# A change to a kernel

A Trainium2 kernel in raw Bass. Each change is traced through the code before it is run; then its result is given, and at the end why.

## The inputs

From the reference program:

~~~python
D_MODEL = 1024
BATCH = 1
SEQ = 4096
DEPTH = 1
DEC_BATCH = 1
DEC_SEQ = 64
PAST_LEN = 4096
CHUNK = 64
RET_HEADS = 4
RET_DK = D_MODEL // 8
RET_DV = D_MODEL // 8
RET_WIDTH = RET_HEADS * RET_DV
ATT_HEAD_DIM = 64
ATT_Q_HEADS = (D_MODEL // 2) // ATT_HEAD_DIM
ATT_KV_HEADS = 2
ATT_GROUP = ATT_Q_HEADS // ATT_KV_HEADS
ATT_WIDTH = ATT_Q_HEADS * ATT_HEAD_DIM
WINDOW = 128
MIX_WIDTH = RET_WIDTH + ATT_WIDTH
IN_WIDTH = (2 * RET_HEADS * RET_DK + RET_HEADS * RET_DV + RET_WIDTH
            + ATT_WIDTH + 2 * ATT_KV_HEADS * ATT_HEAD_DIM + ATT_WIDTH)
ROPE_BASE = 10000.0
NORM_EPS = 1e-6
GN_EPS = 1e-5
kernel_name = "hymba_retention_swa_sink_stream_step"
_drawn_inputs = setup_inputs
def setup_inputs(seed: int = 0) -> dict:
    key = jax.random.key(seed)
    ks = jax.random.split(key, 16)
    f = jnp.float32
    D = D_MODEL
    x_prompt = jax.random.normal(ks[0], (BATCH, SEQ, D), f)
    x_sample = jax.random.normal(ks[1], (DEC_BATCH, DEC_SEQ, D), f)
    c_prompt = jax.random.normal(ks[2], (BATCH, D), f)
    c_sample = jax.random.normal(ks[3], (DEC_BATCH, D), f)
    state_ret = 0.5 * jax.random.normal(ks[4], (DEPTH, DEC_BATCH, RET_HEADS, RET_DK, RET_DV), f)
    cache_k = jax.random.normal(ks[5], (DEPTH, DEC_BATCH, WINDOW, ATT_KV_HEADS, ATT_HEAD_DIM), f)
    cache_v = jax.random.normal(ks[6], (DEPTH, DEC_BATCH, WINDOW, ATT_KV_HEADS, ATT_HEAD_DIM), f)
    norm_g = 1.0 + 0.02 * jax.random.normal(ks[7], (DEPTH, D), f)
    w_ada = 0.5 * jax.random.normal(ks[8], (DEPTH, D, 3 * D), f) * D ** -0.5
    b_ada = 0.01 * jax.random.normal(ks[9], (DEPTH, 3 * D), f)
    w_in = jax.random.normal(ks[10], (DEPTH, D, IN_WIDTH), f) * D ** -0.5
    sink = 0.5 * jax.random.normal(ks[11], (DEPTH, ATT_Q_HEADS), f)
    w_out = jax.random.normal(ks[12], (DEPTH, MIX_WIDTH, D), f) * MIX_WIDTH ** -0.5
    final_g = 1.0 + 0.02 * jax.random.normal(ks[13], (D,), f)
    return {"x_prompt": x_prompt, "x_sample": x_sample, "c_prompt": c_prompt, "c_sample": c_sample,
            "state_ret": state_ret, "cache_k": cache_k, "cache_v": cache_v,
            "norm_g": norm_g, "w_ada": w_ada, "b_ada": b_ada, "w_in": w_in, "sink": sink,
            "w_out": w_out, "final_g": final_g}
def setup_inputs(seed=0):
    import zlib
    import numpy as np
    out = dict(_drawn_inputs(seed))
    spreads = {}
    factors = {'sink': 38.765, 'final_g': 7.524}
    for name, (base, spread) in spreads.items():
        noise = np.random.default_rng([zlib.crc32(name.encode()), seed]).standard_normal(out[name].shape)
        drawn = base * np.exp(spread * noise) if base else spread * noise
        out[name] = __import__('jax').numpy.asarray(drawn.astype(out[name].dtype))
    for name, factor in factors.items():
        out[name] = (out[name] * factor).astype(out[name].dtype)
    return out
~~~

## The kernel

This version passes the check below. Parts that the changes do not touch are left out, as marked.

~~~python
import itertools
from contextlib import ExitStack
import concourse.bass as bass
from concourse import mybir
F32 = mybir.dt.float32
F32R = mybir.dt.float32r
ALU = mybir.AluOpType
ACT = mybir.ActivationFunctionType
P = 128
D = 1024
KC = D // P
SEQ = 4096
NT = SEQ // P
SAMPLE = NT
HALF = P // 2
COLS = 512
RH = 4
DK = 128
HD = 64
# ... lines 20 to 22 left out
KV = 256
# ... lines 24 to 28 left out
def build_program(nc, x_prompt, x_sample, c_prompt, c_sample, state_ret, cache_k, cache_v, norm_g, w_ada,
# ... lines 30 to 34 left out
    with ctx:
# ... lines 36 to 55 left out
        zero = small[:, 25:26]
# ... lines 57 to 98 left out
        aqk_row = sb("aqk_row", [P, 4, 160])
        aqk_f = sb("aqk_f", [P, 4, 5, 32])
        aq_h = sb("aq_h", [P, 4, P], F32R)
        aq_l = sb("aq_l", [P, 4, P], F32R)
        ak_h = sb("ak_h", [P, 3, P], F32R)
        ak_l = sb("ak_l", [P, 3, P], F32R)
        v_rows = [sb(f"v_row{u}", [P, P]) for u in range(2)]
        v_prev = sb("v_prev", [P, P])
        a_gates = [sb(f"a_gate{u}", [P, COLS]) for u in range(2)]
        g_t = sb("g_t", [P, 4, 4, 32])
        yr_in = sb("yr_in", [P, COLS])
        yr_f = sb("yr_f", [P, 4, P])
        o_part = yr_f[:, :, :].rearrange("p k r -> p (k r)")
        yh = sb("yh", [P, KC, P], F32R)
        yl = sb("yl", [P, KC, P], F32R)
        out_gate = sb("out_gate", [P, D])
# ... lines 115 to 118 left out
        old_keys_t = old_k[:, 1]
        tiny_b = sb("tiny_b", [P, 80])
        neg_sink = tiny_b[:, 0:8]
# ... lines 122 to 124 left out
        sums = tiny_b[:, 32:56].rearrange("p (n s) -> p n s", s=3)
        den = tiny_b[:, 56:64]
        rden = tiny_b[:, 64:72]
        sinks = tiny_b[:, 72:80]
        xts = [xt0, xt1]
# ... lines 130 to 132 left out
        bank = [ctx.enter_context(nc.psum_tensor(f"bank{i}", [P, COLS], F32)) for i in range(8)]
# ... lines 134 to 136 left out
        qv_b, kg_b, out0_b, out1_b = bank[0:4]
# ... lines 138 to 140 left out
        c_tanh, c_ready, const_set, ada_used, mod_rows_out, mod_transposed, mod_ready = (
            sem(n) for n in ("c_tanh", "c_ready", "const_set", "ada_used", "mod_rows_out",
                             "mod_transposed", "mod_ready"))
        w_hi_done, w_lo_done, gate_rows, gate_stored, b_rows_loaded = (
            sem(n) for n in ("w_hi_done", "w_lo_done", "gate_rows", "gate_stored", "b_rows_loaded"))
# ... lines 146 to 159 left out
        fixed_loaded, out_tab_loaded, last_yr_loaded, hb_loaded, yr_loaded, cache_loaded, newer_loaded, older_v_loaded, kv_out = (
            sem(n) for n in ("fixed_loaded", "out_tab_loaded", "last_yr_loaded", "hb_loaded", "yr_loaded", "cache_loaded", "newer_loaded",
                             "older_v_loaded", "kv_out"))
        xb_loaded = [sem(f"xb{u}_loaded") for u in range(2)]
        y_stored = [sem(f"y{u}_stored") for u in range(2)]
        b_set, b_split, bh_hi, zb_ready = (sem(n) for n in ("b_set", "b_split", "bh_hi", "zb_ready"))
        kv_done, aq_done, qk_turned, qk_hi, qk_lo, v_shifted, old_turned = (
            sem(n) for n in ("kv_done", "aq_done", "qk_turned", "qk_hi", "qk_lo", "v_shifted", "old_turned"))
        aqk_stored, aqk_loaded, g_stored, g_loaded = (
            sem(n) for n in ("aqk_stored", "aqk_loaded", "g_stored", "g_loaded"))
        p_stored = [sem(f"p{half}_stored") for half in range(2)]
        p_loaded = [sem(f"p{half}_loaded") for half in range(2)]
        sb_ready, max_done, bias_done, sarg_done, exp_done, pt_done, pv_ready = (
            sem(n) for n in ("sb_ready", "max_done", "bias_done", "sarg_done", "exp_done", "pt_done", "pv_ready"))
        ag_tanh, ag_done, den_done, rden_done, gate_scaled, gate_turned, ya_done, ya_hi, ya_lo = (
            sem(n) for n in ("ag_tanh", "ag_done", "den_done", "rden_done", "gate_scaled", "gate_turned", "ya_done",
                             "ya_hi", "ya_lo"))
# ... lines 177 to 180 left out
        yr_hi, yr_split, o0_ready, o1_ready, o0_read, o1_read, x0_added, x1_added = (
            sem(n) for n in ("yr_hi", "yr_split", "o0_ready", "o1_ready", "o0_read", "o1_read", "x0_added", "x1_added"))
# ... lines 183 to 185 left out
        def wait(eng, s, value):
            if not (isinstance(value, int) and value <= 0):
                eng.wait_ge(s, value)
# ... lines 189 to 192 left out
        def heads(ap, n=RH):
            return ap.rearrange("p (h d) -> p h d", h=n)
# ... lines 195 to 215 left out
        split_pieces = [n for n, p in enumerate(pieces) if p[0] in ("w", "kv")]
# ... lines 217 to 258 left out
        def phase_tiles(eng, slot, last, lead=1):
# ... lines 260 to 266 left out
        def key_rows(rows):
            return aqk_row[rows, :, P:P + 32]
        def by_blocks(ap):
            return ap.rearrange("p (j e c) -> p e j c", j=4, e=2)
        def blocked(ap):
            return ap.rearrange("p (e j c) -> p e j c", e=2, j=4)
        def h_of(i, t):
            return (yh, yl) if static(i) and t == 1 else (hh0, hl0)
        def y_of(i, t):
            return (hh0, hl0) if static(i) and t == SAMPLE else (yh, yl)
        def key_slots(ak, u):
            return ak[:, 0:3:2, :] if u else ak[:, 1:2, :]
        def window(ak, rows, u, c):
            first = P * u + HALF * c
            return ak[rows, :, :].rearrange("p s r -> p (s r)")[:, first:first + 3 * HALF]
        def pair_of(aq, half):
            return aq[:, 2 * half:2 * half + 2, :].rearrange("p c (t l r) -> p (c t) l r", t=2, l=2)
        def quarter(cols, b):
            return cols[32 * b:32 * (b + 1)]
# ... lines 286 to 295 stand in the diff
            return static(i) and t in (0, SAMPLE)
        @block.sync
        def _(sp):
# ... lines 299 to 405 left out
            def aqk_out(i, u):
                t = 2 * i + u
                wait(sp, kv_done, t + 1)
                wait(sp, aq_done, t + 1)
                if static(i) and t == SAMPLE:
                    sp.wait_ge(newer_loaded, 32)
                store_blocks(aqk_dram[t], aqk_row, aqk_stored)
                if static(i) and t in (NT - 1, SAMPLE):
                    k_new, v_new = (k_prompt, v_prompt) if t == NT - 1 else (k_sample, v_sample)
                    sp.dma_start(k_new.rearrange("p (b c) -> p b c", b=4), key_rows(slice(0, P))).then_inc(kv_out, 16)
                    sp.dma_start(v_new, v_rows[u][:, :]).then_inc(kv_out, 16)
            def aqk_in(i, u):
                t = 2 * i + u
                wait(sp, aqk_stored, 4 * 16 * (t + 1))
                if static(i) and t in (NT - 1, SAMPLE):
                    sp.wait_ge(kv_out, 32 * (t - NT + 2))
                sp.dma_start(aqk_row[:, :, :].rearrange("p b n -> p (b n)"), aqk_dram[t]).then_inc(aqk_loaded, 16)
# ... lines 423 to 433 left out
            sp.dma_start(out_gate[:, :], gate_dram[0:1, :].partition_broadcast(P)).then_inc(out_tab_loaded, 16)
            sp.dma_start(fin_g[:, :], final_g.partition_broadcast(P)).then_inc(out_tab_loaded, 16)
            load_blocks(yr_in, yr_dram[0], yr_loaded)
            def slot_b(i, u):
                t = 2 * i + u
# ... lines 439 to 444 stand in the diff
                if static(i) and t == SAMPLE:
                    sp.wait_ge(qk_turned, t)
                    sp.dma_start(key_rows(slice(0, HALF)), cache_k[HALF:P, :].rearrange("p (b c) -> p b c", b=4)
                                 ).then_inc(newer_loaded, 16)
                    sp.wait_ge(v_shifted, t - 1)
                    sp.dma_start(v_rows[u][0:HALF, :], cache_v[HALF:P, :]).then_inc(newer_loaded, 16)
                if static(i) and t == SAMPLE + 1:
# ... lines 452 to 469 stand in the diff
                    sp.dma_start(out_gate[:, :], gate_dram[1:2, :].partition_broadcast(P)).then_inc(out_tab_loaded, 16)
                if not static(i) or t >= 3:
                    wait(sp, fin_done, t - 2)
                    if static(i) and t - 3 == SAMPLE:
                        sp.dma_start(y_sample, xts[1 - u][HALF:P, :]).then_inc(y_stored[1 - u], 16)
# ... lines 475 to 504 left out
        def _(pool):
# ... lines 506 to 539 left out
            def slot_b(i, u):
                t = 2 * i + u
                if not static(i) or t >= 3:
# ... lines 543 to 546 left out
                    nc.gpsimd.tensor_tensor(meansq, meansq, norm_eps, ALU.add).then_inc(fmean_done, 1)
                    wait(pool, fmean_done, t - 2)
                    nc.gpsimd.tensor_tensor(rstd, meansq, neg_half[:, 0:1], ALU.pow).then_inc(frstd_done, 1)
                if static(i) and t == SAMPLE + 1:
                    pool.wait_ge(y_stored[0], 16 * (NT // 2))
# ... lines 552 to 558 stand in the diff
        def _(act):
            act.wait_ge(c_loaded, 48)
            nc.scalar.activation(c_th, c_in, ACT.Tanh, scale=0.5).then_inc(c_tanh, 1)
# ... lines 562 to 568 left out
            def modulate(i, u, sample=False, chunks=range(KC)):
# ... lines 570 to 579 left out
                for k in chunks:
# ... lines 581 to 585 left out
                    last = nc.scalar.activation(hf[:, k, lo:P], src, ACT.Identity, bias=h_shift[:, k, c:c + 1],
                                                scale=h_scale[:, k, c:c + 1])
                last.then_inc(h_done, 1)
            def split_hb(i, u):
                t = 2 * i + u
                wait(act, hb_loaded, 16 * (t + 1))
                if static(i) and t == 0:
                    act.wait_ge(za_ready, 4 * (SAMPLE + 1))
# ... lines 594 to 600 stand in the diff
                front = not static(i) or t <= SAMPLE
                back = not static(i) or t >= 1
# ... lines 603 to 642 left out
            def softmax(i, u, half):
# ... lines 644 to 648 left out
                for g in range(2):
                    scores_g = s_banks[2 * half + g]
                    for c in range(2):
                        m = 4 * half + 2 * g + c
                        whole, part = 2 * c * P, P + c * HALF
                        nc.scalar.activation(p_out[:, :, g, 2 * c, :],
                                             scores_g[:, whole:whole + P].rearrange("p (b c) -> p b c", b=4), ACT.Exp,
                                             bias=s_bias[:, m:m + 1], scale=SCORE_SCALE, accum_out=sums[:, m, 0:1])
                        nc.scalar.activation(p_out[:, 2 * c:2 * c + 2, g, 1, :],
                                             scores_g[:, part:part + HALF].rearrange("p (b c) -> p b c", b=2), ACT.Exp,
                                             bias=s_bias[:, m:m + 1], scale=SCORE_SCALE, accum_out=sums[:, m, 1:2])
# ... lines 660 to 684 stand in the diff
                    wait(act, x0_added, t - 2)
                    wait(act, fsum_done, t - 3)
                    nc.scalar.activation(squares[:, 0:COLS], xr[:, 0:COLS], ACT.Square, scale=D ** -0.5, accum_out=ssq[:, 0:1]).then_inc(fsq0_done, 1)
                    wait(act, x1_added, t - 2)
                    wait(act, fsq0_done, t - 2)
                    nc.scalar.activation(squares[:, COLS:D], xr[:, COLS:D], ACT.Square, scale=D ** -0.5, accum_out=ssq[:, 1:2]).then_inc(fsq_done, 1)
                if ending:
                    softmax(*prev, 0)
                    softmax(*prev, 1)
# ... lines 694 to 741 stand in the diff
            V = nc.vector
            dve.wait_ge(c_tanh, 1)
# ... lines 744 to 765 left out
            def split_hb(i, u):
                t = 2 * i + u
                wait(dve, bh_hi, t + 1)
                V.tensor_tensor(h_of(i, t)[1][:, :, :], hf[:, :, :], h_of(i, t)[0][:, :, :].bitcast(F32),
                                ALU.subtract).then_inc(b_split, 1)
# ... lines 771 to 780 left out
            def slot(i, u):
                t = 2 * i + u
                front = not static(i) or t <= SAMPLE
                back = not static(i) or t >= 1
# ... lines 785 to 810 left out
                if back:
# ... lines 812 to 820 left out
                    for h in range(RH):
                        cols = slice(h * DK, (h + 1) * DK)
# ... lines 823 to 910 left out
            front = slice(0, KC // 2)
# ... lines 912 to 915 left out
            back = slice(KC // 2, KC)
# ... lines 917 to 927 left out
            def row_max(i, u, half):
# ... lines 929 to 949 left out
            def turn_p(i, u, half):
                t = 2 * i + u
                wait(dve, p_loaded[half], 16 * (t + 1))
                wait(dve, pv_ready, t)
                V.transpose(s_row[:, half].rearrange("p b n -> p (b n)"),
                            p_in[:, half].rearrange("p b n -> p (b n)")).then_inc(pt_done, 1)
            def split_yr(i, u):
# ... lines 957 to 971 left out
                y_hi, y_lo = y_of(i, t)
                if static(i) and t in (0, SAMPLE):
                    dve.wait_ge(zb_ready, 3 * 2 if t == 0 else 3 * (SAMPLE + 1))
                else:
                    wait(dve, o1_ready, t)
# ... lines 977 to 982 stand in the diff
                mid = not static(i) or 1 <= t <= SAMPLE + 1
# ... lines 984 to 1015 stand in the diff
                    wait(dve, frstd_done, t - 2)
                    V.scalar_tensor_tensor(xts[1 - u][:, :], xts[1 - u][:, :], rstd, fin_g[:, :], ALU.mult, ALU.mult).then_inc(fin_done, 1)
# ... lines 1018 to 1047 stand in the diff
                    split_hb(*nxt)
                if mid:
                    turn_p(*prev, 1)
                if static(i) and t == 0:
                    for n in range(B_OUT_LATE, len(pieces)):
                        split_lo(dve, n)
                if static(i) and t == NT - 1:
# ... lines 1055 to 1104 stand in the diff
            mm = nc.tensor.matmul
            def dense(out, xh, xl, weights, part=(0, 1, 2), chunks=range(KC), first=True, last=True):
                w_hi, w_lo = weights
                passes = [(xh, w_hi), (xh, w_lo), (xl, w_hi)]
                for n in part:
                    a, b = passes[n]
                    for k in chunks:
                        ins = mm(out, a[:, k, :], b[:, k, :], start=first and n == part[0] and k == chunks[0],
                                 stop=last and n == part[-1] and k == chunks[-1])
                return ins
            def group(g):
                return wh[:, g], wl[:, g]
# ... lines 1117 to 1136 left out
            def dense_first(out, g):
# ... lines 1138 to 1154 left out
                pe.wait_ge(w_lo_done, 2 * g + 2)
                return dense(out, hh0, hl0, group(g), part=(1,), first=False)
            def dense_kv(i, u):
                t = 2 * i + u
                wait(pe, b_split, t + 1)
# ... lines 1160 to 1165 stand in the diff
            def slot(i, u):
                t = 2 * i + u
                front = not static(i) or t <= SAMPLE
                back = not static(i) or t >= 1
                first = static(i) and t == 0
# ... lines 1171 to 1227 left out
                if front:
                    wait(pe, zk_read, t + 1)
                    early, late = ((0, 2), (1,)) if first else ((0, 1), (2,))
# ... lines 1231 to 1253 left out
            def scores(i, u):
                t = 2 * i + u
                if static(i) and t == 0:
                    pe.wait_ge(b_set, 2)
                wait(pe, qk_hi, t + 1)
                wait(pe, qk_lo, t + 1)
                for half in range(2):
                    wait(pe, exp_done, 2 * (t - 1) + half + 1)
                    for c in range(2):
                        for n, (q, k) in enumerate(((aq_h, ak_h), (aq_h, ak_l), (aq_l, ak_h))):
                            for g in range(2):
                                rows = slice(g * HD, (g + 1) * HD)
                                last = mm(s_banks[2 * half + g][:, c * 3 * HALF:(c + 1) * 3 * HALF],
                                          q[rows, 2 * half + c, :],
                                          window(k, rows, u, c), start=n == 0, stop=n == 2, tile_position=(g * HD, 0))
                    last.then_inc(sb_ready, 1)
            def weigh(i, u):
                t = 2 * i + u
                if static(i) and t == SAMPLE:
                    pe.wait_ge(older_v_loaded, 32)
                    pe.wait_ge(newer_loaded, 32)
                else:
                    wait(pe, v_shifted, t)
                wait(pe, kv_done, t + 1)
# ... lines 1278 to 1286 stand in the diff
                           tile_position=(0, g * HD))
                for g in range(2):
# ... lines 1289 to 1322 stand in the diff
                        wait(pe, ya_hi, t - 1)
                        wait(pe, ya_lo, t - 1)
                        wait(pe, o0_read, t - 2)
                        dense(out0_b[:, :], *y, group(2)).then_inc(o0_ready, 1)
                        wait(pe, o1_read, t - 2)
# ... lines 1328 to 1333 left out
                    else:
                        wait(pe, o0_read, t - 2)
                        dense(out0_b[:, :], *y, group(2), chunks=range(4), last=False)
                        wait(pe, o1_read, t - 2)
                        dense(out1_b[:, :], *y, group(3), chunks=range(4), last=False)
                        wait(pe, ya_hi, t - 1)
# ... lines 1340 to 1346 stand in the diff
                    weigh(*prev)
            phase_tiles(pe, slot_b, SAMPLE + 2, lead=2)
def tables():
# ... lines 1350 to 1396 left out
~~~

## The check

Each version is built for the chip and then run in the instruction-level simulator with its race detector on. The run must end, and the outputs must be finite and agree with the reference within bounds. A version can fail by a data race, a semaphore race, a deadlock, NaN or inf, wrong values, a read of memory that it has not written, or a refusal by the build. The simulator fills memory that was never written with NaN and refuses most reads of bytes that still belong to an earlier tile.

## Change 1, to the kernel above

~~~diff
--- before.py
+++ after.py
@@ -286,10 +286,12 @@
         def queries_f(half):
             return aqk_f[:, :, 2 * half:2 * half + 2, :]
         def weighed(i, t, c):
-            second = kg_b if static(i) and t >= NT - 1 else out0_b
+            second = kg_b if static(i) and (t == 0 or t >= NT - 1) else out0_b
             return (second if c else qv_b)[:, 0:KV]
+        def v_of(i, u):
+            return old_keys_t if static(i) and i == 0 and u == 0 else v_rows[u]
         def ag_bank(i, t):
-            return out0_b if static(i) and t == 0 else kg_b
+            return (out0_b, out1_b)[t] if static(i) and t <= 1 else kg_b
         def static(i):
             return isinstance(i, int)
         def pe_turns(i, t):
@@ -439,6 +441,7 @@
                 front = not static(i) or 1 <= t <= SAMPLE
                 mid = not static(i) or 1 <= t <= SAMPLE + 1
                 prev = (i + (u - 1) // 2, (u + 1) % 2)
+                starting = static(i) and t in (1, 2)
                 if not static(i) or 1 <= t < SAMPLE:
                     wait(sp, b_split, t + 1)
                     sp.dma_start(hf[:, :, :].rearrange("p k r -> p (k r)"), h_dram[t + 1]).then_inc(hb_loaded, 16)
@@ -452,18 +455,21 @@
                     sp.wait_ge(pv_ready, t - 1)
                     for again in range(2):
                         sp.dma_start(v_prev[HALF * again:HALF * (again + 1), :], cache_v[0:HALF, :]).then_inc(older_v_loaded, 16)
+                if starting:
+                    aqk_out(i, u)
+                    aqk_in(i, u)
                 if mid:
                     for half in range(2):
                         wait(sp, exp_done, 2 * (t - 1) + half + 1)
                         store_blocks(p_dram[2 * (t - 1) + half], p_in[:, half], p_stored[half])
                     p_back(*prev, 0)
-                if front:
+                if front and not starting:
                     aqk_out(i, u)
                 if mid:
                     p_back(*prev, 1)
                     wait(sp, gate_scaled, t)
                     store_blocks(g_dram[t - 1], a_gates[1 - u][:, :].rearrange("p (b n) -> p b n", b=4), g_stored)
-                if front:
+                if front and not starting:
                     aqk_in(i, u)
                 if static(i) and t == SAMPLE + 2:
                     sp.wait_ge(o1_read, NT)
@@ -552,7 +558,7 @@
                     nc.gpsimd.memset(xt0[0:HALF, :], 0.0).then_inc(b_set, 1)
                 if not static(i) or 1 <= t < SAMPLE:
                     wait(pool, pv_ready, t)
-                    nc.gpsimd.tensor_tensor(v_prev[:, :], v_rows[1 - u][:, :], zero.to_broadcast([P, P]),
+                    nc.gpsimd.tensor_tensor(v_prev[:, :], (old_keys_t if static(i) and t == 1 else v_rows[1 - u])[:, :], zero.to_broadcast([P, P]),
                                             ALU.add).then_inc(v_shifted, 1)
             phase_tiles(pool, slot_b, SAMPLE + 3, lead=2)
         @block.scalar
@@ -594,7 +600,7 @@
                 if static(i) and t == 1:
                     act.wait_ge(out_ready, SAMPLE + 1)
                 else:
-                    wait(act, zb_ready, 3 * t)
+                    wait(act, zb_ready, 3 if static(i) and t == 2 else 3 * t)
                 nc.scalar.activation(h_of(i, t)[0][:, :, :], hf[:, :, :], ACT.Copy).then_inc(bh_hi, 1)
             def slot(i, u):
                 t = 2 * i + u
@@ -660,25 +666,75 @@
                 wait(act, sarg_done, n)
                 nc.scalar.activation(sums[:, 4 * half:4 * half + 4, 2], sink_arg[:, 4 * half:4 * half + 4],
                                      ACT.Exp).then_inc(exp_done, 1)
+            def kv_rows_out(i, u):
+                t = 2 * i + u
+                wait(act, zb_ready, 3 * t + 1)
+                wait(act, qk_turned, t)
+                if not (static(i) and t == 2):
+                    wait(act, v_shifted, t - 1)
+                rows = slice(HALF if static(i) and t == SAMPLE else 0, P)
+                nc.scalar.activation(key_rows(rows), kg_b[rows, 0:P].rearrange("p (b c) -> p b c", b=4), ACT.Copy)
+                nc.scalar.activation(v_of(i, u)[rows, :], kg_b[rows, P:2 * P], ACT.Copy).then_inc(kv_done, 1)
+            def aq_rows_out(i, u):
+                t = 2 * i + u
+                wait(act, zb_ready, 3 * t + 2)
+                for g in range(2):
+                    last = nc.scalar.activation(aqk_row[:, 2 * g:2 * g + 2, 0:P].rearrange("p e (j c) -> p e j c", j=4),
+                                                by_blocks(qv_b[:, g * KV:(g + 1) * KV]), ACT.Copy)
+                last.then_inc(aq_done, 1)
+            def gate_tanh(i, u):
+                t = 2 * i + u
+                wait(act, zb_ready, 3 * t + 3)
+                wait(act, gate_turned, t - 1)
+                for g in range(2):
+                    cols = slice(g * KV, (g + 1) * KV)
+                    last = nc.scalar.activation(blocked(a_gates[u][:, cols]), by_blocks(ag_bank(i, t)[:, cols]), ACT.Tanh, scale=0.5)
+                last.then_inc(ag_tanh, 1)
+            def gated_hi(i, t):
+                wait(act, ya_done, t - 1)
+                if static(i) and t == 2:
+                    act.wait_ge(zb_ready, 3 * 2)
+                wait(act, o1_ready, t - 2)
+                nc.scalar.activation(y_of(i, t - 2)[0][:, 4:8, :].rearrange("p j (i r) -> p j i r", i=4),
+                                     g_t[:, :, :, :].rearrange("p i j r -> p j i r"), ACT.Copy).then_inc(ya_hi, 1)
+            def queries_hi(i, u):
+                t = 2 * i + u
+                wait(act, qk_turned, t + 1)
+                wait(act, sb_ready, 2 * t)
+                for half in range(2):
+                    nc.scalar.activation(pair_of(aq_h, half), queries_f(half), ACT.Copy)
+                if static(i) and t == SAMPLE:
+                    act.wait_ge(old_turned, 1)
+                    nc.scalar.activation(ak_h[:, 0, :], old_keys_t, ACT.Copy)
+                nc.scalar.activation(key_slots(ak_h, u).rearrange("p s (i r) -> p s i r", i=4),
+                                     aqk_f[:, :, 4, :].unsqueeze(1).to_broadcast([P, 1 + u, 4, 32]),
+                                     ACT.Copy).then_inc(qk_hi, 1)
+            def first_tiles():
+                split_hb(1, 0)
+                kv_rows_out(0, 1)
+                aq_rows_out(0, 1)
+                gate_tanh(0, 1)
+                softmax(0, 0, 0)
+                softmax(0, 0, 1)
+                queries_hi(0, 1)
+                kv_rows_out(1, 0)
+                aq_rows_out(1, 0)
+                softmax(0, 1, 0)
+                softmax(0, 1, 1)
+                gated_hi(1, 2)
+                gate_tanh(1, 0)
+                split_hb(1, 1)
+                queries_hi(1, 0)
             def slot_b(i, u):
                 t = 2 * i + u
                 front = not static(i) or t <= SAMPLE
                 mid = not static(i) or 1 <= t <= SAMPLE + 1
                 back = not static(i) or 2 <= t <= SAMPLE + 2
                 prev = (i + (u - 1) // 2, (u + 1) % 2)
-                def kv_rows_out():
-                    wait(act, zb_ready, 3 * t + 1)
-                    wait(act, qk_turned, t)
-                    wait(act, v_shifted, t - 1)
-                    rows = slice(HALF if static(i) and t == SAMPLE else 0, P)
-                    nc.scalar.activation(key_rows(rows), kg_b[rows, 0:P].rearrange("p (b c) -> p b c", b=4), ACT.Copy)
-                    nc.scalar.activation(v_rows[u][rows, :], kg_b[rows, P:2 * P], ACT.Copy).then_inc(kv_done, 1)
-                def aq_rows_out():
-                    wait(act, zb_ready, 3 * t + 2)
-                    for g in range(2):
-                        last = nc.scalar.activation(aqk_row[:, 2 * g:2 * g + 2, 0:P].rearrange("p e (j c) -> p e j c", j=4),
-                                                    by_blocks(qv_b[:, g * KV:(g + 1) * KV]), ACT.Copy)
-                    last.then_inc(aq_done, 1)
+                if static(i) and t in (1, 2):
+                    if t == 1:
+                        first_tiles()
+                    return
                 ending = static(i) and t == SAMPLE + 1
                 def squares_of_row():
                     xr = xts[1 - u]
@@ -694,48 +750,27 @@
                 elif not static(i) or t >= 3:
                     squares_of_row()
                 if back:
-                    wait(act, ya_done, t - 1)
-                    if static(i) and t == 2:
-                        act.wait_ge(zb_ready, 3 * 2)
-                    wait(act, o1_ready, t - 2)
-                    nc.scalar.activation(y_of(i, t - 2)[0][:, 4:8, :].rearrange("p j (i r) -> p j i r", i=4),
-                                         g_t[:, :, :, :].rearrange("p i j r -> p j i r"), ACT.Copy).then_inc(ya_hi, 1)
-                if static(i) and t == 1:
-                    kv_rows_out()
+                    gated_hi(i, t)
                 if ending:
                     squares_of_row()
                 elif mid:
                     softmax(*prev, 0)
-                if front and not (static(i) and t == 1):
-                    kv_rows_out()
+                if front:
+                    kv_rows_out(i, u)
                 if mid and not ending:
                     softmax(*prev, 1)
                 if front:
-                    aq_rows_out()
+                    aq_rows_out(i, u)
                     if static(i) and t == 0:
                         split_hb(0, 1)
-                    wait(act, zb_ready, 3 * t + 3)
-                    wait(act, gate_turned, t - 1)
-                    for g in range(2):
-                        cols = slice(g * KV, (g + 1) * KV)
-                        last = nc.scalar.activation(blocked(a_gates[u][:, cols]), by_blocks(ag_bank(i, t)[:, cols]), ACT.Tanh, scale=0.5)
-                    last.then_inc(ag_tanh, 1)
+                    gate_tanh(i, u)
                 if not static(i) or 2 <= t + 1 <= SAMPLE:
                     split_hb(i + (u + 1) // 2, (u + 1) % 2)
                 if static(i) and t == 0:
                     for n in range(B_OUT_LATE, len(pieces)):
                         split_hi(act, n)
                 if front:
-                    wait(act, qk_turned, t + 1)
-                    wait(act, sb_ready, 2 * t)
-                    for half in range(2):
-                        nc.scalar.activation(pair_of(aq_h, half), queries_f(half), ACT.Copy)
-                    if static(i) and t == SAMPLE:
-                        act.wait_ge(old_turned, 1)
-                        nc.scalar.activation(ak_h[:, 0, :], old_keys_t, ACT.Copy)
-                    nc.scalar.activation(key_slots(ak_h, u).rearrange("p s (i r) -> p s i r", i=4),
-                                         aqk_f[:, :, 4, :].unsqueeze(1).to_broadcast([P, 1 + u, 4, 32]),
-                                         ACT.Copy).then_inc(qk_hi, 1)
+                    queries_hi(i, u)
             phase_tiles(act, slot_b, SAMPLE + 3, lead=2)
         @block.vector
         def _(dve):
@@ -977,6 +1012,120 @@
                 V.tensor_copy(y_hi[:, 0:4, :], turned[:, :, :]).then_inc(yr_hi, 1)
                 wait(dve, yr_hi, t + 1)
                 V.tensor_tensor(y_lo[:, 0:4, :], turned[:, :, :], y_hi[:, 0:4, :].bitcast(F32), ALU.subtract).then_inc(yr_split, 1)
+            ya = g_t[:, :, :, :].rearrange("p i j r -> p j i r")
+            def gated(i, t):
+                wait(dve, pv_ready, t - 1)
+                wait(dve, gate_turned, t - 1)
+                for c in range(2):
+                    ya_c = g_t[:, 2 * c:2 * c + 2, :, :].rearrange("p t (h l) r -> p h t (l r)", h=2)
+                    last = V.tensor_tensor(ya_c, weighed(i, t - 2, c).rearrange("p (h t n) -> p h t n", h=2, t=2), ya_c, ALU.mult)
+                last.then_inc(ya_done, 1)
+            def gated_lo(i, t):
+                wait(dve, ya_hi, t - 1)
+                wait(dve, o1_ready, t - 2)
+                y_hi, y_lo = y_of(i, t - 2)
+                V.tensor_tensor(y_lo[:, 4:8, :].rearrange("p j (i r) -> p j i r", i=4), ya,
+                                y_hi[:, 4:8, :].rearrange("p j (i r) -> p j i r", i=4).bitcast(F32),
+                                ALU.subtract).then_inc(ya_lo, 1)
+            def scale_gate(t, u):
+                wait(dve, exp_done, 2 * t)
+                wait(dve, gate_scaled, t - 1)
+                V.tensor_reduce(den, sums, mybir.AxisListType.X, ALU.add).then_inc(den_done, 1)
+                wait(dve, den_done, t)
+                for c, b, l in itertools.product(range(2), repeat=3):
+                    last = V.reciprocal(quarter(rden, 2 * c + b).rearrange("p (h l g) -> p h l g", h=2, l=2)[:, :, l, :],
+                                        quarter(den, 2 * b + l).rearrange("p (h g c) -> p h g c", h=2, g=2)[:, :, :, c])
+                last.then_inc(rden_done, 1)
+                wait(dve, rden_done, t)
+                wait(dve, ag_done, t)
+                for b in range(4):
+                    ag = heads(a_gates[1 - u][:, b * P:(b + 1) * P], 4)
+                    r = rden.rearrange("p (j g) -> p g j", g=2)[:, b // 2, :].unsqueeze(2).to_broadcast([P, 4, 32])
+                    last = V.scalar_tensor_tensor(ag, ag, 0.5, r, ALU.mult, ALU.mult)
+                last.then_inc(gate_scaled, 1)
+            def gate_of(i, u):
+                t = 2 * i + u
+                wait(dve, ag_tanh, t + 1)
+                for b in range(4):
+                    ag = heads(a_gates[u][:, b * P:(b + 1) * P], 4)
+                    z = by_blocks(ag_bank(i, t)[:, (b // 2) * KV:(b // 2 + 1) * KV])[:, b % 2]
+                    last = V.scalar_tensor_tensor(ag, ag, 1.0, z, ALU.add, ALU.mult)
+                last.then_inc(ag_done, 1)
+            def turn_queries(t):
+                wait(dve, aqk_loaded, 16 * (t + 1))
+                wait(dve, qk_hi, t)
+                wait(dve, qk_lo, t)
+                V.transpose(aqk_f[:, :, :, :].rearrange("p i j r -> p (i j r)"),
+                            aqk_row[:, :, :].rearrange("p b n -> p (b n)")).then_inc(qk_turned, 1)
+            def queries_lo(i, u):
+                t = 2 * i + u
+                wait(dve, qk_hi, t + 1)
+                for half in range(2):
+                    V.tensor_tensor(pair_of(aq_l, half), queries_f(half), pair_of(aq_h, half).bitcast(F32), ALU.subtract)
+                if static(i) and t == SAMPLE:
+                    dve.wait_ge(old_turned, 1)
+                    V.tensor_tensor(ak_l[:, 0, :], old_keys_t, ak_h[:, 0, :].bitcast(F32), ALU.subtract)
+                V.tensor_tensor(key_slots(ak_l, u).rearrange("p s (i r) -> p s i r", i=4),
+                                aqk_f[:, :, 4, :].unsqueeze(1).to_broadcast([P, 1 + u, 4, 32]),
+                                key_slots(ak_h, u).rearrange("p s (i r) -> p s i r", i=4).bitcast(F32),
+                                ALU.subtract).then_inc(qk_lo, 1)
+            def turn_gate(t, u):
+                wait(dve, g_loaded, 16 * t)
+                wait(dve, ya_lo, t - 1)
+                wait(dve, ya_hi, t - 1)
+                V.transpose(g_t[:, :, :, :].rearrange("p i j r -> p (i j r)"), a_gates[1 - u][:, :]).then_inc(gate_turned, 1)
+            def first_out(i, u):
+                t = 2 * i + u
+                xr = xts[u]
+                wait(dve, o0_ready, t - 1)
+                wait(dve, x1_added, t - 2)
+                wait(dve, yr_split, t - 1)
+                V.tensor_tensor(o_part, out0_b[:, :], out_gate[:, 0:COLS], ALU.mult).then_inc(o0_read, 1)
+                wait(dve, xb_loaded[u], 16 * i)
+                wait(dve, o0_read, t - 1)
+                V.tensor_tensor(xr[:, 0:COLS], xr[:, 0:COLS], o_part, ALU.add).then_inc(x0_added, 1)
+            def second_out(i, u):
+                t = 2 * i + u
+                xr = xts[u]
+                wait(dve, o1_ready, t - 1)
+                wait(dve, x0_added, t - 1)
+                V.tensor_tensor(o_part, out1_b[:, :], out_gate[:, COLS:D], ALU.mult).then_inc(o1_read, 1)
+                wait(dve, o1_read, t - 1)
+                V.tensor_tensor(xr[:, COLS:D], xr[:, COLS:D], o_part, ALU.add).then_inc(x1_added, 1)
+            def first_tiles():
+                dve.wait_ge(fixed_loaded, 16)
+                for b in range(4):
+                    last = V.tensor_scalar(quarter(neg_sink, b).rearrange("p (h g c) -> p h g c", h=2, g=2),
+                                           quarter(sinks, b).rearrange("p (g h l) -> p h g l", g=2, h=2)
+                                           [:, :, :, b % 2:b % 2 + 1].to_broadcast([32, 2, 2, 2]), -1.0, None, ALU.mult)
+                last.then_inc(const_set, 1)
+                dve.wait_ge(const_set, 3)
+                split_hb(1, 0)
+                gate_of(0, 1)
+                row_max(0, 0, 0)
+                row_max(0, 0, 1)
+                split_yr(0, 0)
+                turn_queries(1)
+                scale_gate(1, 1)
+                queries_lo(0, 1)
+                turn_p(0, 0, 0)
+                row_max(0, 1, 0)
+                turn_p(0, 0, 1)
+                turn_gate(1, 1)
+                row_max(0, 1, 1)
+                gated(1, 2)
+                gated_lo(1, 2)
+                turn_queries(2)
+                scale_gate(2, 0)
+                gate_of(1, 0)
+                split_hb(1, 1)
+                queries_lo(1, 0)
+                dve.wait_ge(out_tab_loaded, 32)
+                first_out(1, 0)
+                second_out(1, 0)
+                turn_p(0, 1, 0)
+                turn_p(0, 1, 1)
+                turn_gate(2, 0)
             def slot_b(i, u):
                 t = 2 * i + u
                 front = not static(i) or t <= SAMPLE
@@ -984,32 +1133,17 @@
                 back = not static(i) or 2 <= t <= SAMPLE + 2
                 prev = (i + (u - 1) // 2, (u + 1) % 2)
                 nxt = (i + (u + 1) // 2, (u + 1) % 2)
-                ya = g_t[:, :, :, :].rearrange("p i j r -> p j i r")
-                if static(i) and t == 1:
-                    dve.wait_ge(fixed_loaded, 16)
-                    for b in range(4):
-                        last = V.tensor_scalar(quarter(neg_sink, b).rearrange("p (h g c) -> p h g c", h=2, g=2),
-                                               quarter(sinks, b).rearrange("p (g h l) -> p h g l", g=2, h=2)
-                                               [:, :, :, b % 2:b % 2 + 1].to_broadcast([32, 2, 2, 2]), -1.0, None, ALU.mult)
-                    last.then_inc(const_set, 1)
-                    dve.wait_ge(const_set, 3)
+                if static(i) and t in (1, 2):
+                    if t == 1:
+                        first_tiles()
+                    return
                 if back:
-                    wait(dve, pv_ready, t - 1)
-                    wait(dve, gate_turned, t - 1)
-                    for c in range(2):
-                        ya_c = g_t[:, 2 * c:2 * c + 2, :, :].rearrange("p t (h l) r -> p h t (l r)", h=2)
-                        last = V.tensor_tensor(ya_c, weighed(i, t - 2, c).rearrange("p (h t n) -> p h t n", h=2, t=2), ya_c, ALU.mult)
-                    last.then_inc(ya_done, 1)
+                    gated(i, t)
                 if mid and not (static(i) and t == SAMPLE + 1):
                     row_max(*prev, 0)
                     row_max(*prev, 1)
                 if back:
-                    wait(dve, ya_hi, t - 1)
-                    wait(dve, o1_ready, t - 2)
-                    y_hi, y_lo = y_of(i, t - 2)
-                    V.tensor_tensor(y_lo[:, 4:8, :].rearrange("p j (i r) -> p j i r", i=4), ya,
-                                    y_hi[:, 4:8, :].rearrange("p j (i r) -> p j i r", i=4).bitcast(F32),
-                                    ALU.subtract).then_inc(ya_lo, 1)
+                    gated_lo(i, t)
                 if static(i) and t == SAMPLE + 1:
                     split_yr(i + (u - 1) // 2, (u + 1) % 2)
                 if not static(i) or t >= 3:
@@ -1018,30 +1152,11 @@
                 if back and not (static(i) and t - 2 >= NT - 1):
                     split_yr(i - 1, u)
                 if mid:
-                    wait(dve, exp_done, 2 * t)
-                    wait(dve, gate_scaled, t - 1)
-                    V.tensor_reduce(den, sums, mybir.AxisListType.X, ALU.add).then_inc(den_done, 1)
-                    wait(dve, den_done, t)
-                    for c, b, l in itertools.product(range(2), repeat=3):
-                        last = V.reciprocal(quarter(rden, 2 * c + b).rearrange("p (h l g) -> p h l g", h=2, l=2)[:, :, l, :],
-                                            quarter(den, 2 * b + l).rearrange("p (h g c) -> p h g c", h=2, g=2)[:, :, :, c])
-                    last.then_inc(rden_done, 1)
-                    wait(dve, rden_done, t)
-                    wait(dve, ag_done, t)
-                    for b in range(4):
-                        ag = heads(a_gates[1 - u][:, b * P:(b + 1) * P], 4)
-                        r = rden.rearrange("p (j g) -> p g j", g=2)[:, b // 2, :].unsqueeze(2).to_broadcast([P, 4, 32])
-                        last = V.scalar_tensor_tensor(ag, ag, 0.5, r, ALU.mult, ALU.mult)
-                    last.then_inc(gate_scaled, 1)
+                    scale_gate(t, u)
                 if static(i) and t == 0:
                     split_hb(0, 1)
                 if front:
-                    wait(dve, ag_tanh, t + 1)
-                    for b in range(4):
-                        ag = heads(a_gates[u][:, b * P:(b + 1) * P], 4)
-                        z = by_blocks(ag_bank(i, t)[:, (b // 2) * KV:(b // 2 + 1) * KV])[:, b % 2]
-                        last = V.scalar_tensor_tensor(ag, ag, 1.0, z, ALU.add, ALU.mult)
-                    last.then_inc(ag_done, 1)
+                    gate_of(i, u)
                 if mid:
                     turn_p(*prev, 0)
                 if not static(i) or 2 <= t + 1 <= SAMPLE:
@@ -1055,50 +1170,19 @@
                     dve.wait_ge(cache_loaded, 8 * 16)
                     V.transpose(old_keys_t, old_keys).then_inc(old_turned, 1)
                 if front:
-                    wait(dve, aqk_loaded, 16 * (t + 1))
-                    wait(dve, qk_hi, t)
-                    wait(dve, qk_lo, t)
-                    V.transpose(aqk_f[:, :, :, :].rearrange("p i j r -> p (i j r)"),
-                                aqk_row[:, :, :].rearrange("p b n -> p (b n)")).then_inc(qk_turned, 1)
-                    wait(dve, qk_hi, t + 1)
-                    for half in range(2):
-                        V.tensor_tensor(pair_of(aq_l, half), queries_f(half), pair_of(aq_h, half).bitcast(F32), ALU.subtract)
-                    if static(i) and t == SAMPLE:
-                        dve.wait_ge(old_turned, 1)
-                        V.tensor_tensor(ak_l[:, 0, :], old_keys_t, ak_h[:, 0, :].bitcast(F32), ALU.subtract)
-                    V.tensor_tensor(key_slots(ak_l, u).rearrange("p s (i r) -> p s i r", i=4),
-                                    aqk_f[:, :, 4, :].unsqueeze(1).to_broadcast([P, 1 + u, 4, 32]),
-                                    key_slots(ak_h, u).rearrange("p s (i r) -> p s i r", i=4).bitcast(F32),
-                                    ALU.subtract).then_inc(qk_lo, 1)
-                def turn_gate():
-                    wait(dve, g_loaded, 16 * t)
-                    wait(dve, ya_lo, t - 1)
-                    wait(dve, ya_hi, t - 1)
-                    V.transpose(g_t[:, :, :, :].rearrange("p i j r -> p (i j r)"), a_gates[1 - u][:, :]).then_inc(gate_turned, 1)
-                if mid and not back:
-                    turn_gate()
+                    turn_queries(t)
+                    queries_lo(i, u)
                 if back:
-                    if static(i) and t in (2, SAMPLE + 2):
-                        dve.wait_ge(out_tab_loaded, 32 if t == 2 else 48)
-                    xr = xts[u]
-                    wait(dve, o0_ready, t - 1)
-                    wait(dve, x1_added, t - 2)
-                    wait(dve, yr_split, t - 1)
-                    V.tensor_tensor(o_part, out0_b[:, :], out_gate[:, 0:COLS], ALU.mult).then_inc(o0_read, 1)
-                    wait(dve, xb_loaded[u], 16 * i)
-                    wait(dve, o0_read, t - 1)
-                    V.tensor_tensor(xr[:, 0:COLS], xr[:, 0:COLS], o_part, ALU.add).then_inc(x0_added, 1)
+                    if static(i) and t == SAMPLE + 2:
+                        dve.wait_ge(out_tab_loaded, 48)
+                    first_out(i, u)
                     if static(i) and t == SAMPLE:
                         split_yr(i + (u - 1) // 2, (u + 1) % 2)
                     if mid and not (static(i) and t == SAMPLE + 1):
-                        turn_gate()
-                    wait(dve, o1_ready, t - 1)
-                    wait(dve, x0_added, t - 1)
-                    V.tensor_tensor(o_part, out1_b[:, :], out_gate[:, COLS:D], ALU.mult).then_inc(o1_read, 1)
-                    wait(dve, o1_read, t - 1)
-                    V.tensor_tensor(xr[:, COLS:D], xr[:, COLS:D], o_part, ALU.add).then_inc(x1_added, 1)
+                        turn_gate(t, u)
+                    second_out(i, u)
                     if static(i) and t == SAMPLE + 1:
-                        turn_gate()
+                        turn_gate(t, u)
             phase_tiles(dve, slot_b, SAMPLE + 3, lead=2)
         @block.tensor
         def _(pe):
@@ -1160,6 +1244,8 @@
                 if static(i) and t == 0:
                     pe.wait_ge(w_lo_done, split_no[B_KV] + 1)
                     pe.wait_ge(rg_done, SAMPLE + 1)
+                elif static(i) and t == 2:
+                    pe.wait_ge(kv_done, 2)
                 else:
                     wait(pe, ag_done, t)
                 dense(kg_b[:, 0:KV], *h_of(i, t), (wkvh, wkvl)).then_inc(zb_ready, 1)
@@ -1278,9 +1364,10 @@
                 wait(pe, ag_done, SAMPLE + 1 if static(i) and t == NT - 1 else t + 1)
                 wait(pe, o0_read, t)
                 wait(pe, pt_done, 2 * t + 2)
+                newer = v_of(i, u)
                 p_t = s_row[:, :, :, :].rearrange("p h i (g k r) -> p (h i) g k r", g=2, k=3)
                 for c in range(2):
-                    v = v_rows[u] if c else v_prev
+                    v = newer if c else v_prev
                     for g in range(2):
                         cols = slice(g * HD, (g + 1) * HD)
                         mm(weighed(i, t, c)[cols, :], v[:, cols], p_t[:, :, g, 2 * c, :], start=True, stop=False,
@@ -1289,34 +1376,58 @@
                     cols = slice(g * HD, (g + 1) * HD)
                     for c in range(2):
                         rows = slice(c * HALF, (c + 1) * HALF)
-                        v = v_prev if c else v_rows[u]
+                        v = v_prev if c else newer
                         last = mm(weighed(i, t, c)[cols, :], v[rows, cols], p_t[rows, :, g, 1, :], start=False, stop=True,
                                   tile_position=(c * HALF, g * HD))
                 last.then_inc(pv_ready, 1)
+            def first_tiles():
+                dense_kv(0, 1)
+                pe.wait_ge(aq_done, 1)
+                dense(qv_b[:, :], *h_of(0, 1), group(0)).then_inc(zb_ready, 1)
+                dense(ag_bank(0, 1)[:, :], *h_of(0, 1), group(1)).then_inc(zb_ready, 1)
+                scores(0, 0)
+                dense_kv(1, 0)
+                pe.wait_ge(aq_done, 2)
+                dense(qv_b[:, :], *h_of(1, 2), group(0)).then_inc(zb_ready, 1)
+                scores(0, 1)
+                y = y_of(1, 0)
+                pe.wait_ge(w_lo_done, len(split_pieces))
+                pe.wait_ge(yr_split, 1)
+                pe.wait_ge(ag_done, 2)
+                dense(out0_b[:, :], *y, group(2), chunks=range(4), last=False)
+                dense(out1_b[:, :], *y, group(3), chunks=range(4), last=False)
+                pe.wait_ge(aq_done, 3)
+                pe.wait_ge(kv_done, 3)
+                weigh(0, 0)
+                pe.wait_ge(ya_done, 1)
+                dense(kg_b[:, :], *h_of(1, 2), group(1)).then_inc(zb_ready, 1)
+                pe.wait_ge(ya_hi, 1)
+                pe.wait_ge(ya_lo, 1)
+                dense(out0_b[:, :], *y, group(2), chunks=range(4, 8), first=False).then_inc(o0_ready, 1)
+                dense(out1_b[:, :], *y, group(3), chunks=range(4, 8), first=False).then_inc(o1_ready, 1)
+                dense_kv(1, 1)
+                weigh(0, 1)
             def slot_b(i, u):
                 t = 2 * i + u
                 front = not static(i) or 1 <= t <= SAMPLE
                 mid = not static(i) or 1 <= t <= SAMPLE + 1
                 back = not static(i) or 2 <= t <= SAMPLE + 2
                 prev = (i + (u - 1) // 2, (u + 1) % 2)
-                early = static(i) and t in (1, 2)
-                if mid and not early and not (static(i) and t == SAMPLE + 1):
+                if static(i) and t in (1, 2):
+                    if t == 1:
+                        first_tiles()
+                    return
+                if mid and not (static(i) and t == SAMPLE + 1):
                     scores(*prev)
                 if front:
-                    dense_kv(i, u)
-                    if static(i) and t == 2:
-                        weigh(0, 0)
-                    if early:
-                        scores(*prev)
+                    if not (static(i) and t == 3):
+                        dense_kv(i, u)
                     wait(pe, ya_done, t - 1)
                     wait(pe, aq_done, t)
                     dense(qv_b[:, :], *h_of(i, t), group(0)).then_inc(zb_ready, 1)
                     wait(pe, kv_done, t + 1)
                     dense(kg_b[:, :], *h_of(i, t), group(1)).then_inc(zb_ready, 1)
                 if back:
-                    if static(i) and t == 2:
-                        pe.wait_ge(w_lo_done, len(split_pieces))
-                        pe.wait_ge(ag_done, 1)
                     y = y_of(i, t - 2)
                     wait(pe, yr_split, t - 1)
                     if not (static(i) and t > SAMPLE):
@@ -1340,7 +1451,7 @@
                         wait(pe, ya_lo, t - 1)
                         dense(out0_b[:, :], *y, group(2), chunks=range(4, 8), first=False).then_inc(o0_ready, 1)
                         dense(out1_b[:, :], *y, group(3), chunks=range(4, 8), first=False).then_inc(o1_ready, 1)
-                if mid and not (static(i) and t == 1):
+                if mid:
                     wait(pe, aq_done, t + 1 if front else t)
                     if not front:
                         wait(pe, ya_done, t - 1)
~~~

### Trace

1. Hunks in order.
- Helpers: `weighed` puts the second bank of t=0 in `kg_b`. `v_of` keeps tile 0's values in `old_keys_t`. `ag_bank` gives t=1 `out1_b`.
- SP: for t=1,2, `aqk_out`/`aqk_in` move ahead of the p stores.
- Pool: the t=1 shift reads `old_keys_t`.
- ACT: `split_hb` of tile 2 waits `zb_ready` 3 instead of 6. Helpers are factored out, and `first_tiles` replaces slots 1 and 2.
- DVE: the same factoring, with a new order.
- PE: `dense_kv(1,0)` waits `kv_done` 2. `weigh` uses `newer`. `first_tiles` includes `dense_kv(1,1)`, so slot 3 skips it.

2. PE `first_tiles`, with waits and counts:
- P1 `dense_kv(0,1)`: b_split 2, ag_done 1, gives zb 4.
- P2: aq_done 1, qv_b, zb 5. P3: out1_b, zb 6.
- P4 `scores(0,0)`: qk_hi/lo 1, sb_ready 2.
- P5 `dense_kv(1,0)`: b_split 3, kv_done 2, zb 7.
- P6: aq_done 2, zb 8.
- P7 `scores(0,1)`: qk_hi/lo 2, exp_done 1 and 2, sb_ready 4.
- P8: yr_split 1, ag_done 2, first halves into out0_b and out1_b.
- P9: aq_done 3, kv_done 3, pt_done 2, `weigh(0,0)`, pv_ready 1.
- P10: ya_done 1, kg_b, zb 9. P11: ya_hi/lo 1, o0_ready 1 and o1_ready 1.
- P12 `dense_kv(1,1)`: b_split 4, ag_done 3, zb 10.
- P13 `weigh(0,1)`: v_shifted 1, o0_read 1, pt_done 4, pv_ready 2.

3. Does a cycle form up to P8? ACT splits tile 2 (zb 3), then does kv (zb 4, kv_done 2), aq (zb 5, aq_done 2) and tanh (zb 6). DVE gives b_split 3 from bh_hi 3, then ag_done 2, the maxima of tile 0 after P4, and yr_split 1 with zb 6. ACT's two softmaxes reach exp_done 2. SP stores and reloads aqk at kv_done 2 and aq_done 2 before it asks for exp_done. DVE's `turn_queries(1)` therefore gets `aqk_loaded` 32; `scale_gate(1,1)` needs exp_done 2 and ag_done 1; ACT's `queries_hi(0,1)` gives qk_hi 2, and `queries_lo` gives qk_lo 2. P7 and P8 open.

4. From P9: ACT's kv and aq of tile 2 need zb 7, zb 8 and qk_turned 2, all met. DVE's `turn_p(0,0,*)` needs the p reload, which follows exp_done 1 and 2. `row_max(0,1,0)` needs P7. P9 fires. `turn_gate(1,1)` takes the g reload behind gate_scaled 1. `gated` then has pv_ready 1 and gate_turned 1. ACT's `gated_hi` stands behind softmax(0,1,0/1), whose maxima DVE issues before `gated`. So ya_hi 1 and ya_lo 1 arrive, and P10 and P11 open.

5. DVE's tail: `turn_queries(2)` needs aqk_loaded 48. SP reaches it after tile 3's hf load (b_split 3), kv_done 3 and aq_done 3. `gate_of(1,0)` needs ag_tanh 3, which needs zb 9 and gate_turned 1. Tile 3's split needs hb_loaded 64 and zb 9. `queries_lo(1,0)` needs qk_hi 3, which needs qk_turned 3 and sb_ready 4. `first_out` needs P11. `turn_p(0,1,*)` needs pv_ready 1 and exp_done 3 and 4. P12 and P13 open. SP's remaining lines per slot (475 to 504) and the bodies of `p_back` are left out; no printed wait closes a cycle.

6. Is hh0 overwritten too soon by the weaker `zb_ready` 3? `h_of` gives tile 1 `yh, yl`; hh0 belongs to tile 0, whose three products end at 3. Tile 3 waits 9, after P10. Tile 1's yh is reused by `split_yr(0,0)` and `gated_hi`, both behind zb 6. Closed.

7. Bank kg_b: P1's data is read before kv_done 2, which P5 waits for. P5's data is read before kv_done 3, which P9 waits for. P9's output is read by `gated(1,2)`, whose `weighed(1,0,c)` picks kg_b as the writer's `weighed(0,0,c)` does; P10 waits ya_done 1. P10's data is read by tanh and `gate_of`; P12 waits ag_done 3. P12's data is read by ACT at t=3, and slot 3's group(1) waits kv_done 4. The Trainium skill's PSUM page forbids two engines in one bank and quadrant at once; every hand-over here carries a count.

8. Bank qv_b: P2 is freed by aq_done 2, P6 by aq_done 3, P9 by ya_done 1 (waited at P10, ahead of P13), and P13 by slot 3's ya_done 2.

9. Banks out0_b and out1_b: tile 0's gate in out0_b is released by ag_done 1, tile 1's in out1_b by ag_done 2 before P8. P11 closes the open sums in the same banks, and no other start touches them meanwhile, since `weigh(0,0)` went to kg_b. P13 writes out0_b after o0_read 1. Is P3 early on out1_b? Its users in the first phase stand in left-out lines; P1 and P2 already wait for DVE's ag_done 1 and ACT's aq_done 1, both behind those engines' first-phase work.

10. Values: tile 0 goes to `old_keys_t` at t=0, is read by `weigh(0,0)` and by Pool after pv_ready 1. Tile 2 writes v_rows[0] with no `v_shifted` wait. Was there an earlier reader? Neither reader of tile 0 names v_rows[0] now, so it closes. Tile 3 writes v_rows[1] after v_shifted 2, and Pool's copy for t=2 waits pv_ready 2. `weigh(1,0)` gets v_rows[0], as i is 1. v_prev is rewritten after pv_ready 1 and read by P13 after v_shifted 1.

11. Is `old_keys_t` free and legal? It is copied whole into `ak_h[:, 0, :]`, so it is 128 columns wide in SBUF. The printed transpose into it stands in the late part of slot_b, behind cache_loaded. The allocation of `old_k` is left out, so an alias cannot be tested.

12. Softmax buffers: `sums` is reduced by `scale_gate(1,1)`, with den_done waited, before `row_max(0,1,0)` feeds the next exponentials. The p buffer's halves are transposed before the matching `row_max(0,1,half)`. `turn_p(0,1)` overwrites s_row after pv_ready 1. The body of `row_max` is left out.

13. Queries and gates: aq_h and ak slots are rewritten at sb_ready 2 and 4; aq_l follows qk_hi. aqk_row is rewritten after qk_turned 1 and 2. a_gates[0] is rewritten after gate_turned 1. g_t is rewritten by `turn_gate(2,0)` after ya_hi and ya_lo 1. A pending a_gates[1] use ends with gate_turned 2, before t=3's tanh.

14. Slot 3: PE runs scores(1,0), skips the kv product that P12 did, and produces zb 11 and 12. ACT's `3*t+1` is 10, as P12 gave. DVE's `gated(1,3)` reads qv_b and out0_b, matching P13. The totals match the steady formulas. A symbolic i keeps the general branches.

15. Forecast: no fault found. The riskiest new access is `weigh(0,0)` into kg_b, closed by `pe.wait_ge(kv_done, 3)` before it and `pe.wait_ge(ya_done, 1)` after. Residual doubt lies in the left-out SP lines and the storage of `old_k`. The version should pass.

Verdict before the run: it passes the check (chance of passing: 83 in 100).

### Result

The version passed the check. It also gave the right result on a Trainium2 chip.

## Why change 1 passed

A near version deadlocked:

~~~text
DeadlockException: Deadlock detected!
simulate(): machine quiescent with 15 timeline(s) still parked — deadlock:
  Core 0: PL waits for PE, PE waits for ACT, ACT waits for PL.
  The program has branches, so an instruction said to be still to come may never run.
  Core 0: PL is stuck at I-1325 (TensorTensor, kernel.py:559): pv_ready (Sem201) is 0 and must be >= 1. PE I-5840 (Matmult, kernel.py
~~~

From that version to this one:

~~~diff
--- before.py
+++ after.py
@@ -289,4 +289,6 @@
             second = kg_b if static(i) and (t == 0 or t >= NT - 1) else out0_b
             return (second if c else qv_b)[:, 0:KV]
+        def v_of(i, u):
+            return old_keys_t if static(i) and i == 0 and u == 0 else v_rows[u]
         def ag_bank(i, t):
             return (out0_b, out1_b)[t] if static(i) and t <= 1 else kg_b
@@ -557,5 +559,5 @@
                 if not static(i) or 1 <= t < SAMPLE:
                     wait(pool, pv_ready, t)
-                    nc.gpsimd.tensor_tensor(v_prev[:, :], v_rows[1 - u][:, :], zero.to_broadcast([P, P]),
+                    nc.gpsimd.tensor_tensor(v_prev[:, :], (old_keys_t if static(i) and t == 1 else v_rows[1 - u])[:, :], zero.to_broadcast([P, P]),
                                             ALU.add).then_inc(v_shifted, 1)
             phase_tiles(pool, slot_b, SAMPLE + 3, lead=2)
@@ -669,8 +671,9 @@
                 wait(act, zb_ready, 3 * t + 1)
                 wait(act, qk_turned, t)
-                wait(act, v_shifted, t - 1)
+                if not (static(i) and t == 2):
+                    wait(act, v_shifted, t - 1)
                 rows = slice(HALF if static(i) and t == SAMPLE else 0, P)
                 nc.scalar.activation(key_rows(rows), kg_b[rows, 0:P].rearrange("p (b c) -> p b c", b=4), ACT.Copy)
-                nc.scalar.activation(v_rows[u][rows, :], kg_b[rows, P:2 * P], ACT.Copy).then_inc(kv_done, 1)
+                nc.scalar.activation(v_of(i, u)[rows, :], kg_b[rows, P:2 * P], ACT.Copy).then_inc(kv_done, 1)
             def aq_rows_out(i, u):
                 t = 2 * i + u
@@ -1362,7 +1365,8 @@
                 wait(pe, o0_read, t)
                 wait(pe, pt_done, 2 * t + 2)
+                newer = v_of(i, u)
                 p_t = s_row[:, :, :, :].rearrange("p h i (g k r) -> p (h i) g k r", g=2, k=3)
                 for c in range(2):
-                    v = v_rows[u] if c else v_prev
+                    v = newer if c else v_prev
                     for g in range(2):
                         cols = slice(g * HD, (g + 1) * HD)
@@ -1373,5 +1377,5 @@
                     for c in range(2):
                         rows = slice(c * HALF, (c + 1) * HALF)
-                        v = v_prev if c else v_rows[u]
+                        v = v_prev if c else newer
                         last = mm(weighed(i, t, c)[cols, :], v[rows, cols], p_t[rows, :, g, 1, :], start=False, stop=True,
                                   tile_position=(c * HALF, g * HD))
~~~

The easiest place to break is the early start of tile 2. PE's `weigh(0, 0)` now stands behind `pe.wait_ge(kv_done, 3)`, so tile 2's values must be written before tile 0's product.

In the near version ACT's third kv copy waited `wait(act, v_shifted, t - 1)`, which is 1 at t=2. Pool gives `v_shifted` 1 only after `wait(pool, pv_ready, t)` with t=1, and `pv_ready` 1 comes only from `weigh(0, 0)`. That closes the ring: Pool on PE, PE on ACT, ACT on Pool. The message names Pool's wait: `pv_ready` is 0 and must be >= 1. The message is cut off before it gives the waits of PE and ACT. By program order they are likely PE's `aq_done` 3, which stands just before its `kv_done` 3 and which ACT gives only after the kv copy, and ACT's `v_shifted` 1.

The passing version skips the wait by `if not (static(i) and t == 2)`. That is safe because `v_of` puts tile 0's values in `old_keys_t`. Pool's copy at t=1 and `newer` in `weigh` read them there, so no reader of tile 0 needs `v_rows[0]` when tile 2 overwrites it. Dropping the wait without the move would put that overwrite before both readers, since `weigh(0, 0)` waits for `kv_done` 3 and Pool's copy for `pv_ready` 1, so both would read tile 2's values (not run). The rule, that a wait must not depend on its own later increment, comes from the code and the message. The chip run is reported as right.

The trace in hindsight. Steps 4 and 10 decided it. Step 4 lists the third kv copy's waits as `zb_ready` 7 and `qk_turned` 2, with no `v_shifted`, so `kv_done` 3 can arrive before `weigh(0, 0)`. Step 10 shows why that is safe: no reader of tile 0 names `v_rows[0]`. The trace did not say that keeping the wait would close a ring, and step 15 ranked the `kg_b` write as riskiest instead.

Steps 5, 9, 11 and 12 rested partly on left-out lines: the `p_back` bodies, the first users of `out1_b`, the storage of `old_k` and the body of `row_max`. The pass shows no fault from them in this check.

To carry over. When a prologue is reordered so that a later tile's copy precedes an earlier tile's product, follow each buffer-reuse wait of that copy back to its increment. If one is dropped to break a ring, check that every reader of the old data, on all engines, uses the new buffer.
